# A change to a kernel

A Trainium2 kernel in Tile. Each change is traced through the code before it is run; then its result is given, and at the end why.

## The inputs

From the reference program:

~~~python
D_MODEL = 1024
BATCH = 1
SEQ = 512
DEPTH = 2
GRID_W = 64
CTX_LEN = 256
HEAD_DIM = 64
GROUP_WIDTH = D_MODEL // 4
MIX_WIDTH = 4 * GROUP_WIDTH
S5_WIDTH = GROUP_WIDTH
S5_CH = 16
S5_GROUPS = S5_WIDTH // S5_CH
S5_STATE = 64
NA_HEADS = GROUP_WIDTH // HEAD_DIM
NA_KR = 8
NA_KC = 16
GQA_Q_HEADS = GROUP_WIDTH // HEAD_DIM
GQA_KV_HEADS = max(GQA_Q_HEADS // 2, 1)
GQA_GROUP = GQA_Q_HEADS // GQA_KV_HEADS
GQA_BLOCK = 128
LRU_WIDTH = GROUP_WIDTH
LRU_BLOCKS = GROUP_WIDTH // HEAD_DIM
LRU_BLOCK_DIM = LRU_WIDTH // LRU_BLOCKS
LRU_CONV = 4
LRU_C = 8.0
D_FF = ((8 * D_MODEL // 3 + 127) // 128) * 128
FFN_RES = 0.5
ROPE_BASE = 10000.0
EPS = 1e-6
N_MOD = 9
IN_SPLITS = (S5_WIDTH,
             NA_HEADS * HEAD_DIM, NA_HEADS * HEAD_DIM, NA_HEADS * HEAD_DIM,
             GQA_Q_HEADS * HEAD_DIM, GQA_KV_HEADS * HEAD_DIM, GQA_KV_HEADS * HEAD_DIM,
             LRU_WIDTH, LRU_WIDTH)
IN_COLS = sum(IN_SPLITS)
~~~

The reference program's inputs, by name, type and shape:

~~~text
x: float32 [1, 512, 1024]
c: float32 [1, 1024]
ctx: float32 [1, 256, 1024]
c_ctx: float32 [1024]
w_ada: float32 [2, 1024, 9216]
b_ada: float32 [2, 9216]
g_ffn1: float32 [2, 1024]
w_ffn1_in: float32 [2, 1024, 5632]
w_ffn1_out: float32 [2, 2816, 1024]
g_mix: float32 [2, 1024]
w_in: float32 [2, 1024, 2048]
w_out: float32 [2, 1024, 1024]
s5_lambda_re: float32 [2, 2, 16, 64]
s5_lambda_im: float32 [2, 2, 16, 64]
s5_log_step: float32 [2, 2, 16]
s5_b_re: float32 [2, 2, 16, 64, 16]
s5_b_im: float32 [2, 2, 16, 64, 16]
s5_c_re: float32 [2, 2, 16, 16, 64]
s5_c_im: float32 [2, 2, 16, 16, 64]
s5_d: float32 [2, 256]
s5_w_glu: float32 [2, 256, 256]
na_rpb: float32 [2, 4, 15, 31]
gqa_q_norm: float32 [2, 64]
gqa_k_norm: float32 [2, 64]
lru_conv_w: float32 [2, 4, 256]
lru_conv_b: float32 [2, 256]
lru_w_a: float32 [2, 2, 4, 64, 64]
lru_b_a: float32 [2, 2, 256]
lru_w_x: float32 [2, 2, 4, 64, 64]
lru_b_x: float32 [2, 2, 256]
lru_lambda: float32 [2, 2, 256]
g_ffn2: float32 [2, 1024]
w_ffn2_in: float32 [2, 1024, 5632]
w_ffn2_out: float32 [2, 2816, 1024]
g_final: float32 [1024]
~~~

## The kernel

This version passes the check below. Parts that the changes do not touch are left out, as marked.

~~~python
import math
from contextlib import ExitStack, contextmanager
import numpy as np
import concourse.bass as bass
import concourse.tile as tile
from concourse import mybir
from concourse._compat import with_exitstack
F32 = mybir.dt.float32
F32R = mybir.dt.float32r
AF = mybir.ActivationFunctionType
ALU = mybir.AluOpType
P = 128
D = 1024
NT = D // P
TL = 512
TC = 256
TT = TL + TC
DFF = 2816
NFF = DFF // P
EPS = 1e-6
SLOTS = {"e": 8, "l": 12, "z": 5, "g": 16}
LOG2E = 1.0 / math.log(2.0)
LN2_1 = 0.693359375
LN2_2 = math.log(2.0) - LN2_1
ROUND = 12582912.0
FF = (5, 5, 4, 4, 4)
class Net:
    def __init__(self, ctx, tc, A, out):
        self.tc, self.nc, self.A, self.out = tc, tc.nc, A, out
        self.ctx = ctx
        ent = ctx.enter_context
        self.const = ent(tc.tile_pool(name="const", bufs=1))
        self.small = ent(tc.tile_pool(name="small", bufs=4))
        self.wraw = ent(tc.tile_pool(name="wraw", bufs=3))
        self.wb = ent(tc.tile_pool(name="wb", bufs=2))
        self.psb = ent(tc.tile_pool(name="psb", bufs=2, space=bass.MemoryType.PSUM))
        self.psm = ent(tc.tile_pool(name="psm", bufs=2, space=bass.MemoryType.PSUM))
        self.pool = ent(tc.tile_pool(name="p", bufs=1))
        self.dram = ent(tc.tile_pool(name="dram", bufs=1, space=bass.MemoryType.DRAM))
        self.uid = 0
    def t(self, tag, dt=F32):
        return self.pool.tile([P, TT + 2], dt, name=self.nm(tag), tag=tag, bufs=SLOTS[tag])
    def bank(self, name, tag="psm"):
        return self.psm.tile([P, 512], F32, name=self.nm(name), tag=tag)
    def nm(self, s):
        self.uid += 1
        return f"{s}_{self.uid}"
    def setup(self):
        nc, c = self.nc, self.const
        self.ident = c.tile([P, P], F32, name="ident")
        nc.scalar.dma_start(self.ident, self.A["k_ident"])
        self.ones = c.tile([P, 1], F32, name="ones")
        nc.vector.memset(self.ones, 1.0)
        self.R = c.tile([P, TT], F32, name="R")
        self.ssq = c.tile([P, TT], F32, name="ssq")
        self.mods = [c.tile([P, 72, 2], F32, name=f"mods{l}") for l in range(2)]
        self.cols = [c.tile([P, P], F32, name=f"cols{l}") for l in range(3)]
        self.cos, self.sin = (c.tile([P, TL], F32, name=x) for x in ("cos", "sin"))
        self.perm = c.tile([P, P], F32, name="perm")
        self.bones = c.tile([P, 2], F32, name="bones")
        self.row0 = {}
        n = 0
        for name, r in self.ROWS:
            self.row0[name] = n
            n += r
        self.row0["qk"] = n
        self.nrow = n + 2
        self.load_vectors(2)
        scale = self.ada_steps(0, 2, 2, tags="llllllllllllzzzz")
        raws = [[], []]
        for i, f in enumerate(scale):
            f(0)
            for j in range(6 * i, 6 * i + 6):
                if j < 12:
                    raws[j // 6].append(self.load_rows(j % 6, j // 6))
        self.load_vectors(0)
        for f in scale:
# ... lines 78 to 80 left out
        for j in range(NT):
            self.hg_tile(j, 0, None, gs, TT)
    def setup_rest(self):
        nc = self.nc
        for f in self.ada_steps(0, 0, 2, tags="l" * 16):
            f()
        for j in range(NT):
            self.hg_shift(j, 0, 0)
        self.rms_factor(TT)
        self.load_rpb()
        self.load_vectors(1)
        for t, s in ((self.cos, "k_cos"), (self.sin, "k_sin"), (self.perm, "k_perm"), (self.bones, "k_bones")):
            nc.gpsimd.dma_start(t, self.A[s])
    def load_rpb(self):
        nc = self.nc
        m = 2 * 4 * 15 * 31
        self.rpb = self.dram.tile([m + 128], F32, name="rpb")
        z = self.const.tile([1, 64], F32, name="zrow")
        nc.vector.memset(z, 0.0)
        nc.scalar.dma_start(self.rpb[0:64].unsqueeze(0), z)
        nc.scalar.dma_start(self.rpb[64 + m:128 + m].unsqueeze(0), z)
        nc.scalar.dma_start(self.rpb[64:64 + m].unsqueeze(0), self.A["na_rpb"].rearrange("l h a b -> (l h a b)").unsqueeze(0))
    ROWS = (("b_ada", 72), ("g_ffn1", 8), ("g_mix", 8), ("g_ffn2", 8), ("s5_d", 2), ("lru_conv_w", 8),
            ("lru_conv_b", 2), ("lru_b_a", 4), ("lru_b_x", 4), ("lru_lambda", 4))
    def load_vectors(self, l):
        nc, A, n = self.nc, self.A, self.nrow - 2
        pk = self.small.tile([P, P], F32, name=self.nm("pack"), tag="pack", bufs=2)
        if l < 2:
            for name, r in self.ROWS:
                src = A[name][l]
                if len(src.shape) == 2:
                    src = src.rearrange("a b -> (a b)")
                nc.gpsimd.dma_start(pk[self.row0[name]:self.row0[name] + r, :], src.rearrange("(a p) -> a p", p=P))
            for i, name in enumerate(("gqa_q_norm", "gqa_k_norm")):
                for hh in range(2):
                    nc.gpsimd.dma_start(pk[n + i:n + i + 1, hh * 64:hh * 64 + 64], A[name][l][None, :])
            nr = self.nrow
        else:
            nc.sync.dma_start(pk[0:8, :], A["c"][0].rearrange("(a p) -> a p", p=P))
            nc.sync.dma_start(pk[8:16, :], A["c_ctx"].rearrange("(a p) -> a p", p=P))
            nc.sync.dma_start(pk[16:24, :], A["g_final"].rearrange("(a p) -> a p", p=P))
            nr = 24
        ps = self.bank("pv", "pst")
        nc.tensor.transpose(ps[:, :nr], pk[:nr, :], self.ident[:nr, :nr])
        nc.vector.tensor_copy(self.cols[l][:, :nr], ps[:, :nr])
        if l == 2:
            self.s2 = self.const.tile([P, NT, 2], F32, name="s2")
            for i in range(2):
                nc.scalar.activation(self.s2[:, :, i], self.cols[2][:, 8 * i:8 * i + 8], AF.Silu)
    def col(self, l, name, i=0, n=1):
        o = self.row0[name] + i
        return self.cols[l][:, o:o + n]
    def load_rows(self, t, b):
        raw = self.t("g")
        src = self.A["x"][0, t * P:(t + 1) * P, :] if t < 4 else self.A["ctx"][0, (t - 4) * P:(t - 3) * P, :]
        self.nc.sync.dma_start(raw[:, :512], src[:, b * 512:(b + 1) * 512])
        return raw
    def transpose_rows(self, raws):
        nc = self.nc
        self.h = []
        for j in range(NT):
            ps = self.psb.tile([P, 1024], F32, name=self.nm("px"), tag="psb")
            for t in range(6):
                o = (j % 4) * P
                nc.tensor.transpose(ps[:, t * P:(t + 1) * P], raws[j // 4][t][:, o:o + P], self.ident)
            h = self.t("e")
            (nc.vector.tensor_copy if j % 2 else nc.scalar.copy)(h[:, :TT], ps[:, :TT])
            self.h.append(h)
    def park(self):
        self.hd = self.dram.tile([NT, P, TT], F32, name=self.nm("hd"))
        for j in range(NT):
            self.nc.sync.dma_start(self.hd[j], self.h[j][:, :TT])
    def unpark(self, j, nt):
        self.h[j] = self.t("e")
        self.nc.sync.dma_start(self.h[j][:, :nt], self.hd[j, :, :nt])
    def ada_steps(self, l, q0, nq, per=2, tags=None):
        nc = self.nc
        st = {}
        def load(k0):
            w = nq * 512
            m = min(per, 2048 // w)
            src = self.A["w_ada"][l, :, q0 * 512:q0 * 512 + w].rearrange("(k p) c -> p k c", p=P)
            for k in range(k0, k0 + per, m):
                if tags:
                    for i in range(k, k + m):
                        for q in range(nq):
                            st[i, q] = self.t(tags[i * nq + q])[:, :512]
                            nc.sync.dma_start(st[i, q], src[:, i, q * 512:(q + 1) * 512])
                else:
                    raw = self.wraw.tile([P, m, w], F32, name=self.nm("wa"), tag="wraw")
                    nc.sync.dma_start(raw, src[:, k:k + m, :])
                    for i in range(m):
                        for q in range(nq):
                            st[k + i, q] = raw[:, i, q * 512:(q + 1) * 512]
        def rows(k0, part=None):
            if part != 1:
                load(k0)
            if part == 0:
                return
            if k0 == 0:
                st["ps"] = self.bank("pa")
            ps = st["ps"]
            for k in range(k0, k0 + per):
                for q in range(nq):
                    nc.tensor.matmul(ps[32 * q:32 * q + 2, :], lhsT=self.s2[:, k, :], rhs=st[k, q],
                                     start=(k == 0), stop=(k == NT - 1))
            if k0 + per == NT:
                done()
        def done():
            ps, arow = st["ps"], self.t("z")[:, :512]
            nc.vector.memset(arow, 0.0)
            for q in range(nq):
                nc.scalar.copy(arow[32 * q:32 * q + 2, :], ps[32 * q:32 * q + 2, :])
            pt = self.bank("pt", "pst")
            for b in range(4):
                nc.tensor.transpose(pt[:, b * P:(b + 1) * P], arow[:, b * P:(b + 1) * P], self.ident)
            m, n, c = self.mods[l], 4 * nq, 4 * q0
            src = pt.rearrange("p (b q r) -> p q b r", b=4, q=4)[:, :nq, :, 0:2]
            bias = self.col(l, "b_ada", c, n).rearrange("p (q b) -> p q b", b=4).unsqueeze(3).to_broadcast([P, nq, 4, 2])
            nc.vector.tensor_tensor(m[:, c:c + n, :].rearrange("p (q b) r -> p q b r", b=4), src, bias, ALU.add)
        return [lambda part=None, k=k: rows(k, part) for k in range(0, NT, per)]
    def gain_scale(self, l, gname, mi):
        gs = self.small.tile([P, NT, 2], F32, name=self.nm("gs"), tag="gs", bufs=2)
        g = self.col(l, gname, 0, 8).unsqueeze(2).to_broadcast([P, NT, 2])
        self.nc.vector.scalar_tensor_tensor(gs, self.mods[l][:, 8 * mi:8 * mi + 8, :], 1.0, g, ALU.add, ALU.mult)
        return gs
    def gate(self, l, mi, f):
        gt = self.small.tile([P, NT, 2], F32, name=self.nm("gt"), tag="gt", bufs=2)
        self.nc.vector.tensor_scalar_mul(gt, self.mods[l][:, 8 * mi:8 * mi + 8, :], f)
        return gt
    def segs(self, nt):
        return ((0, TL, 0),) if nt == TL else ((0, TL, 0), (TL, TT, 1))
    def hg_shift(self, j, l, mi):
        h, lo = self.hg[j]
        sh = self.mods[l][:, 8 * mi + j, :]
        self.nc.scalar.copy(h[:, 0:2], sh)
        self.nc.vector.tensor_sub(lo[:, 0:2], sh, h[:, 0:2].bitcast(F32))
    def hg_tile(self, j, l, mi, gs, nt):
        nc = self.nc
        if j == 0:
            self.hg = []
        h, lo = self.t("g", F32R), self.t("g", F32R)
        self.hg.append((h, lo))
        if mi is not None:
            self.hg_shift(j, l, mi)
        for a, b, i in self.segs(nt):
            nc.scalar.activation(h[:, 2 + a:2 + b], self.h[j][:, a:b], AF.Copy, scale=gs[:, j, i:i + 1])
            nc.vector.scalar_tensor_tensor(lo[:, 2 + a:2 + b], self.h[j][:, a:b], gs[:, j, i:i + 1],
                                           h[:, 2 + a:2 + b].bitcast(F32), ALU.mult, ALU.subtract)
        self.sq_tile(j, nt)
    def sq_tile(self, j, nt):
        nc = self.nc
        if j == 0:
            nc.scalar.square(self.ssq[:, :nt], self.h[j][:, :nt])
        else:
            sq = self.small.tile([P, TT], F32, name=self.nm("sq"), tag="sq", bufs=2)
            nc.scalar.square(sq[:, :nt], self.h[j][:, :nt])
            nc.gpsimd.tensor_add(self.ssq[:, :nt], self.ssq[:, :nt], sq[:, :nt])
    def exp_small(self, pool, out, x):
        V, sh = self.nc.vector, list(out.shape)
        k, r, p = (pool.tile(sh, F32, name=self.nm(t), tag=t + str(sh[1]), bufs=1) for t in ("ex_k", "ex_r", "ex_p"))
        i = pool.tile(sh, mybir.dt.int32, name=self.nm("ex_i"), tag="ex_i" + str(sh[1]), bufs=1)
# ... lines 243 to 254 left out
    def rsqrt(self, r, src, scale):
        V, sh = self.nc.vector, list(r.shape)
        v, t = (self.small.tile([P, int(np.prod(sh[1:]))], F32, name=self.nm(x), tag=x + str(len(sh)), bufs=2) for x in ("rs_v", "rs_t"))
# ... lines 258 to 260 left out
        V.tensor_scalar(v, src, scale, EPS, ALU.mult, ALU.add)
        V.tensor_scalar(t.bitcast(I32), v.bitcast(I32), 1, None, ALU.logical_shift_right)
        V.tensor_scalar(r.bitcast(I32), t.bitcast(I32), -1.0, 1597463007.0, ALU.mult, ALU.add)
        for _ in range(3):
# ... lines 265 to 267 left out
    def rms_factor(self, nt):
# ... lines 269 to 273 left out
        r = self.small.tile([P, 8], F32, name=self.nm("r6"), tag="r6")
# ... lines 275 to 282 left out
    def wload(self, src, k0, kn, c0, cn=256):
        raw = self.wraw.tile([P, kn, cn], F32, name=self.nm("wr"), tag="wraw")
        self.nc.sync.dma_start(raw, src[k0 * P:(k0 + kn) * P, c0:c0 + cn].rearrange("(k p) c -> p k c", p=P))
        return raw
    def wsplit(self, raw, kn, o):
        nc = self.nc
        hi = self.wb.tile([P, 8, P], F32R, name=self.nm("wh"), tag="wh")
        lo = self.wb.tile([P, 8, P], F32R, name=self.nm("wl"), tag="wl")
        nc.scalar.copy(hi[:, :kn], raw[:, :, o:o + P])
        nc.vector.tensor_sub(lo[:, :kn], raw[:, :, o:o + P], hi[:, :kn].bitcast(F32))
        return hi, lo
    def mm(self, chunks, w, xs, kn):
        nc = self.nc
        hi, lo = w
        for k in range(kn):
            xh, xl = xs(k)
            for i, (wt, xt) in enumerate(((hi, xl), (lo, xh), (hi, xh))):
                for dst, (a, b) in chunks:
                    nc.tensor.matmul(dst, lhsT=wt[:, k, :], rhs=xt[:, a:b], start=(k == 0 and i == 0),
                                     stop=(k == kn - 1 and i == 2))
    def hgx(self, k):
        return self.hg[k]
    def in_tile(self, w, nt):
        ps = self.psb.tile([P, 1024], F32, name=self.nm("pi"), tag="psb")
        self.mm(self.in_chunks(ps, nt), w, self.hgx, NT)
        return ps
    def in_chunks(self, ps, nt):
        return (ps[:, 254:512], (0, 258)), (ps[:, 512:256 + nt], (258, nt + 2))
    def in_pair(self, wa, wb, nt, late):
        ps = [self.psb.tile([P, 1024], F32, name=self.nm("pi"), tag="psb") for _ in range(2)]
        for i in (1, 0):
            for p, w in zip(ps, (wa, wb)):
                self.mm(self.in_chunks(p, nt)[i:i + 1], w, self.hgx, NT)
            if i:
                late()
        return ps
    def ffn(self, l, w_in, w_out, gate, nt, finish, hooks=(), late=None):
        nc, tc = self.nc, self.tc
        hooks = list(hooks)
        raws = {}
        def pair(f):
            if f >= NFF:
                return
            raws[f] = (self.wload(w_in, 0, NT, f * P), self.wload(w_in, 0, NT, DFF + f * P))
        def ff_in(f):
# ... lines 328 to 336 left out
            bc = self.small.tile([P, 2], F32, name=self.nm("bc"), tag="bc")
# ... lines 338 to 348 left out
            nc.scalar.copy(uh[:, :nt], tb[:, :nt])
            nc.gpsimd.tensor_sub(ul[:, :nt], tb[:, :nt], uh[:, :nt].bitcast(F32))
            return uh, ul
        u = {0: ff_in(0)}
        f0 = 0
        for gi, fn in enumerate(FF):
            for f in range(f0, f0 + fn):
                if f + 1 < NFF:
                    u[f + 1] = ff_in(f + 1)
                if f == f0 + fn - 1:
                    raw = self.wload(w_out, f0, fn, 0)
                for hk in (hooks.pop(0) if hooks else ()):
                    hk()
            last = gi == len(FF) - 1
            if gi == 0:
                gate = gate()
            for j in range(NT):
# ... lines 366 to 368 left out
                ps = self.psb.tile([P, 1024], F32, name=self.nm("po"), tag="psb")
# ... lines 370 to 374 left out
            f0 += fn
        for hs in hooks:
            for hk in hs:
                hk()
    def residual(self, j, ps, gate, nt):
        for a, b, i in self.segs(nt):
            self.nc.vector.scalar_tensor_tensor(self.h[j][:, a:b], ps[:, a:b], gate[:, j, i:i + 1], self.h[j][:, a:b],
                                                ALU.mult, ALU.add)
    def final_tile(self, j):
        nc = self.nc
        self.sq_tile(j, TL)
        g = self.cols[2][:, 16 + j:17 + j]
        hs = self.small.tile([P, TT], F32, name=self.nm("hs"), tag="sq", bufs=2)
        nc.vector.tensor_scalar_mul(hs[:, :TL], self.h[j][:, :TL], g)
        ps = self.bank("pf", "pst")
        for i in range(4):
            nc.tensor.transpose(ps[:, i * P:(i + 1) * P], hs[:, i * P:(i + 1) * P], self.ident)
        for i in range(4):
            (nc.scalar.copy if i % 2 else nc.vector.tensor_copy)(self.tok[i][:, j * P:(j + 1) * P], ps[:, i * P:(i + 1) * P])
    def final(self):
# ... lines 395 to 398 left out
        r = self.small.tile([P, 8], F32, name=self.nm("r6"), tag="r6")
        self.rsqrt(r[:, :4], ps[:, :4], 1.0 / D)
        for i in range(4):
# ... lines 402 to 404 left out
            else:
                nc.vector.tensor_scalar_mul(t, t, r[:, i:i + 1])
            (nc.scalar if i % 2 else nc.sync).dma_start(self.out[0, i * P:(i + 1) * P, :], t)
LOG2PI = 1.0 / (2.0 * math.pi)
PI_1 = 6.28125
# ... lines 410 to 412 left out
AHEAD = 2000
GLU_AT = 8
UNITS = (3, 2)
SPLIT_AT = 6
MIX_AT = 2
class Mixer:
    def __init__(self, net, l, need_ctx):
        self.n, self.l, self.need_ctx = net, l, need_ctx
        self.nc, self.tc, self.A = net.nc, net.tc, net.A
        self.ntq = TT if need_ctx else TL
        self.Y = [None] * NT
        self.out = {}
        self.parts = {}
    def t(self, tag, dt=F32, w=TT):
        return self.n.t(tag, dt)[:, :w]
    def psb(self, name):
        return self.n.psb.tile([P, 1024], F32, name=self.n.nm(name), tag="psb")
    def small_t(self, w, tag, bufs=6):
        return self.n.small.tile([P, w], F32, name=self.n.nm(tag), tag=tag, bufs=bufs)
    def unit_t(self, tag, bufs=3):
        return self.X.tile([P, TT], F32, name=self.n.nm(tag), tag=tag, bufs=bufs)
    def run(self, w_in, w_out, gate, finish):
        n, nt = self.n, self.ntq
        self.w_in = w_in
        n.park()
        side = self.beside()
        for i, (jt, m, tag, way) in enumerate(self.TILES):
            if i % 2 == 0:
                with self.tc.high_priority(offset=AHEAD):
# ... lines 442 to 447 left out
        for _ in self.units:
            pass
        self.scratch(None)
        self.out_proj(w_out, gate, finish)
    def scratch(self, name):
        if hasattr(self, "X"):
            self.held.__exit__(None, None, None)
        if name:
            self.held = self.tc.tile_pool(name=self.n.nm(name), bufs=1, reuse_waits="tile")
            self.X = self.held.__enter__()
    TILES = ((0, 1, "e", 0), (1, 1, "e", 0), (12, 1, "e", 0), (13, 1, "e", 0), (8, 0, "e", 0), (9, 0, "e", 0),
             (10, 1, "e", 0), (11, 1, "e", 0), (14, 0, "e", 0), (15, 0, "e", 0), (2, 0, "l", -1), (3, 0, "l", -1),
             (4, 1, "l", 1), (5, 1, "l", 1), (6, 1, "l", 1), (7, 1, "l", 1))
    def beside(self):
        self.scratch("x5")
        lru, s5 = self.lru(), self.s5()
        self.units = self.attention()
        step = lambda g, k=1: lambda: [next(g) for _ in range(k)]
        side = {1: [self.s5_in], 2: [step(lru)], 3: [step(s5), step(lru)], 4: [step(s5), step(lru, 2)],
                5: [step(s5), step(lru)], 6: [step(s5), step(lru, 2)], 7: [step(s5), step(lru), self.gqa_norm],
                8: [step(s5), self.gqa_scale], 9: [step(s5), self.gqa_turn], 10: [step(s5), self.lru_gate],
                11: [step(s5), lambda: self.scratch("pp"), step(self.units)]}
        for i in range(12, 15):
            side[i] = [step(self.units, UNITS[self.l])]
        return side
    def evac(self, ps, nt, tag, way):
        n, nc = self.n, self.nc
        with self.tc.high_priority(offset=AHEAD):
            bc = n.small.tile([P, 2], F32, name=n.nm("bc"), tag="bc")
# ... lines 477 to 488 left out
    def split(self, src, nt, tag="l", slow=False):
        nc = self.nc
        hi, lo = self.t("l", F32R), self.t(tag, F32R)
        if slow:
            nc.gpsimd.tensor_scalar(hi[:, :nt], src[:, :nt], 1.0, None, ALU.mult)
        else:
            nc.scalar.copy(hi[:, :nt], src[:, :nt])
        (nc.gpsimd if slow else nc.vector).tensor_sub(lo[:, :nt], src[:, :nt], hi[:, :nt].bitcast(F32))
        return hi, lo
    def lru(self):
        n, nc, l, A = self.n, self.nc, self.l, self.A
        col = n.col
        wl = []
        for gi, w in enumerate((A["lru_w_a"], A["lru_w_x"])):
            t = self.t("l", w=512).rearrange("p (k c) -> p k c", c=P)
            nc.gpsimd.memset(t, 0.0)
            for b in range(2):
                src = bass.AP(w.tensor, w[l, 0, b].offset, [[64, 64], [8192, 4], [1, 64]])
                nc.sync.dma_start(t[64 * b:64 * b + 64, :, 64 * b:64 * b + 64], src)
            wl.append(t)
        cl = self.small_t(12, "lcl", 1)
        self.softplus_neg(cl[:, 0:4], col(l, "lru_lambda", 0, 4))
        nc.vector.tensor_scalar_mul(cl[:, 0:4], cl[:, 0:4], 0.5)
        nc.vector.tensor_scalar_mul(cl[:, 4:8], cl[:, 0:4], -1.0)
        hb = self.small_t(8, "lhb", 1)
        for gi, bn in enumerate(("lru_b_a", "lru_b_x")):
            nc.vector.tensor_scalar_mul(hb[:, 4 * gi:4 * gi + 4], col(l, bn, 0, 4), 0.5)
        self.hl = []
        for ct in range(2):
# ... lines 518 to 526 left out
            for dr in range(2):
                k = dr * 2 + ct
                r, i = [], []
                for gi, out in enumerate((r, i)):
                    o = self.t("l")
                    for a, b, _ in n.segs(TT):
# ... lines 533 to 559 left out
    def lru_gate(self):
        nc, nt = self.nc, self.ntq
        for ct in range(2):
            g, y = self.out[14 + ct], self.t("z")
            nc.scalar.activation(g[:, :nt], g[:, :nt], AF.Gelu_apprx_tanh)
            nc.gpsimd.tensor_mul(y[:, :nt], self.hl[ct][:, :nt], g[:, :nt])
            self.Y[6 + ct] = y
# ... lines 567 to 585 left out
    def scores(self, dst, q, k, a, b):
        kh, kl = k
        self.nc.tensor.matmul(dst, lhsT=q, rhs=kl[:, a:b], start=True, stop=False)
        self.nc.tensor.matmul(dst, lhsT=q, rhs=kh[:, a:b], start=False, stop=True)
    def transposed(self, dst, blocks, scalar):
        n, nc = self.n, self.nc
        ps = n.bank("pt", "pst")
        for i, blk in enumerate(blocks):
            nc.tensor.transpose(ps[:, i * P:(i + 1) * P], blk, n.ident)
        w = len(blocks) * P
        (nc.scalar.copy if scalar else nc.vector.tensor_copy)(dst, ps[:, :w])
# ... lines 597 to 616 left out
    def group(self, units, done):
# ... lines 618 to 620 left out
        for u, (score, blocks, vs) in enumerate(units):
            def first(u=u, score=score):
                if u == 0:
                    st["sm"] = self.small_t(8, "sm", 3)
                st[u] = score(st["sm"][:, u:u + 1])
            def second(u=u, blocks=blocks):
                p = st[u]
                pt = self.unit_t("PT")
                h = (blocks + 1) // 2 if blocks > 4 else blocks
                for c, b in enumerate(range(0, blocks, h)):
                    self.transposed(pt[:, b * P:(b + h) * P], [p[:, i * P:(i + 1) * P] for i in range(b, b + h)], (c + u) % 2)
                st[u] = pt
            def third(u=u, vs=vs, blocks=blocks):
                if u == 0:
                    st["o"] = self.n.bank("po")
                for i in range(blocks):
                    self.nc.tensor.matmul(st["o"][:, u * 64:u * 64 + 64], lhsT=st[u][:, i * P:(i + 1) * P], rhs=vs(i),
                                          start=(i == 0), stop=(i == blocks - 1))
                if u == m - 1:
                    done(self.normalised(st["o"], st["sm"], m))
            out.append((first, second, third))
        return out
    def normalised(self, o, sm, m):
        n, nc = self.n, self.nc
        rs = self.small_t(8, "rs", 2)
        nc.vector.reciprocal(rs[:, :m], sm[:, :m])
        yt = self.t("e", w=512)
        nc.vector.tensor_tensor(yt[:, :64 * m].rearrange("p (m c) -> p m c", c=64), o[:, :64 * m].rearrange("p (m c) -> p m c", c=64),
                                rs[:, :m].unsqueeze(2).to_broadcast([P, m, 64]), ALU.mult)
        ps = n.bank("py", "pst")
        for i in range(m // 2):
            nc.tensor.transpose(ps[:, i * P:(i + 1) * P], yt[:, i * P:(i + 1) * P], n.ident)
        return ps
    def ctx_units(self, qs, ks, vs, y):
        nc = self.nc
        units = []
        for u in range(4):
            qi, hh = u // 2, u % 2
            def score(acc, qi=qi, hh=hh):
                ps = self.psb("pc")
                self.scores(ps[:, :TC], qs(hh)[:, TL + qi * P:TL + (qi + 1) * P], ks(hh), TL, TT)
                mx = self.small_t(1, "mx")
                nc.vector.tensor_reduce(mx, ps[:, :TC], mybir.AxisListType.X, ALU.max, negate=True)
                p = self.unit_t("P")
                nc.scalar.activation(p[:, :TC], ps[:, :TC], AF.Exp, bias=mx, accum_out=acc)
                return p
            units.append((score, 2, lambda i, hh=hh: vs(i, hh)))
        return self.group(units, lambda ps: nc.scalar.copy(y()[:, TL:TT], ps[:, :TC]))
    def gqa_norm(self):
# ... lines 670 to 675 left out
        r = n.small.tile([P, 3, 6, 2], F32, name=n.nm("rq"), tag="rq", bufs=1)
        for i, (src, m) in enumerate(zip(self.gts, self.nts)):
# ... lines 678 to 696 left out
    def gqa_scale(self):
        n, nc = self.n, self.nc
        for i, (src, m) in enumerate(zip(self.gts, self.nts)):
            g = n.col(self.l, "qk", 1) if i == 2 else self.gq
            for a, b, _ in n.segs(m):
                pb = n.bank("pb", "pst")
                for o in range(a, b, P):
                    nc.tensor.matmul(pb[:, o - a:o - a + P], lhsT=self.rx[i][:, o:o + P], rhs=n.ident, start=True, stop=True)
                nc.vector.scalar_tensor_tensor(src[:, a:b], src[:, a:b], g, pb[:, :b - a], ALU.mult, ALU.mult)
    def gqa_turn(self):
        n, nc = self.n, self.nc
        for src in self.gts:
            pr = n.bank("pr", "pst")
            nc.tensor.matmul(pr, lhsT=n.perm, rhs=src[:, :TL], start=True, stop=True)
            tmp = self.t("l")
            nc.vector.tensor_mul(tmp[:, :TL], pr, n.sin)
            nc.gpsimd.tensor_mul(src[:, :TL], src[:, :TL], n.cos)
            nc.gpsimd.tensor_add(src[:, :TL], src[:, :TL], tmp[:, :TL])
    def stack_q(self, src, nt, scale=1.0, tag="g"):
        nc, out = self.nc, []
        for hh in range(2):
            a, b = 64 * hh, 64 - 64 * hh
            q = self.n.t(tag, F32R)
            nc.scalar.activation(q[a:a + 64, :nt], src[a:a + 64, :nt], AF.Copy, scale=scale)
            nc.vector.scalar_tensor_tensor(q[b:b + 64, :nt], src[a:a + 64, :nt], scale, q[a:a + 64, :nt].bitcast(F32),
                                           ALU.mult, ALU.subtract)
            out.append(q)
        return out
    def stack_k(self, src, hh, tag="g"):
        nc = self.nc
        a, b = 64 * hh, 64 - 64 * hh
        kh, kl = self.n.t(tag, F32R), self.n.t(tag, F32R)
        nc.scalar.copy(kh[a:a + 64, :TT], src[a:a + 64, :])
        nc.vector.tensor_sub(kl[a:a + 64, :TT], src[a:a + 64, :], kh[a:a + 64, :TT].bitcast(F32))
        for k in (kh, kl):
            nc.gpsimd.dma_start(k[b:b + 64, :TT], k[a:a + 64, :TT])
        return kh, kl
    def stack_ks(self, src):
        nc = self.nc
        kh, kl, kh2, kl2 = (self.n.t("g", F32R) for _ in range(4))
        nc.scalar.copy(kh[:, :TT], src)
        nc.vector.tensor_sub(kl[:, :TT], src, kh[:, :TT].bitcast(F32))
        for k, k2 in ((kh, kh2), (kl, kl2)):
            for a in (0, 64):
                nc.gpsimd.dma_start(k2[a:a + 64, :TT], k[64:128, :TT])
            nc.gpsimd.dma_start(k[64:128, :TT], k[0:64, :TT])
        return (kh, kl), (kh2, kl2)
    def gqa(self, kv):
        n, nc, nt = self.n, self.nc, self.ntq
        keep = {}
        tag = "g" if kv else "e"
        def keys():
            keep["k"] = self.stack_k(self.gts[2], kv, tag)
            self.Y[4 + kv] = self.t("l")
        def queries():
            keep["q"] = self.stack_q(self.gts[kv], nt, tag=tag)
        def v(kt, hh=0):
            return self.gv[:, kt * P + kv * 64:kt * P + kv * 64 + 64]
        units = []
        for u in range(8):
            qi, hh = u // 2, u % 2
            def score(acc, qi=qi, hh=hh):
                ps = self.psb("ps")
                for a, b, _ in n.segs(TT):
                    self.scores(ps[:, a:b], keep["q"][hh][:, qi * P:(qi + 1) * P], keep["k"], a, b)
                mx = self.small_t(1, "mx")
                nc.vector.tensor_reduce(mx, ps[:, :TT], mybir.AxisListType.X, ALU.max, negate=True)
                p = self.unit_t("P")
                nc.scalar.activation(p, ps[:, :TT], AF.Exp, bias=mx, accum_out=acc)
                return p
# ... lines 767 to 773 left out
    MV = (2, 1, 1, 0)
    def na_gather(self, head):
        nc, d = self.nc, self.n.rpb
        g = self.t("e")
        rows = g[:, :384].rearrange("(c r) x -> r c x", r=8)
        for rq in range(8):
            src = bass.AP(d.tensor, d.offset + 64 + ((self.l * 4 + head) * 15 + 7 - rq) * 31 - 16, [[1, 16], [31, 8], [1, 48]])
            nc.sync.dma_start(rows[rq].rearrange("c (k m) -> c k m", k=8), src)
        return g[:, :384].rearrange("p (k m) -> p k m", k=8)
    def na_bias(self, gs, v):
        G = self.nc.gpsimd
        bt = [self.t("e", w=512) for _ in range(2)]
        m0 = (16, 8, 0)[v]
        for hh in range(2):
            G.memset(bt[hh][:, 256:512], 0.0)
            G.tensor_add(bt[hh][:, :256].rearrange("p (m k) -> p m k", k=8), gs[hh][:, :, m0:m0 + 32].rearrange("p k m -> p m k"),
                         self.mask[:, v * 256:v * 256 + 256].rearrange("p (m k) -> p m k", k=8))
        return bt
    def na(self, ht):
        n, nc, nt = self.n, self.nc, self.ntq
        keep = {}
        offs = [64 * i for i in range(7)] + [TL, TL + P]
        def bias():
            if ht == 0:
                self.mask = self.t("e")
                nc.sync.dma_start(self.mask, self.A["k_mask"].rearrange("p v k -> p (v k)"))
            keep["gs"] = [self.na_gather(2 * ht + hh) for hh in range(2)]
        def keys():
            keep["k"] = self.stack_ks(self.out[4 + ht])
        def queries():
            keep["q"] = self.stack_q(self.out[2 + ht], nt, 0.125)
        def values():
            v = self.out[6 + ht]
            keep["v"] = [self.t("l") for _ in range(2)]
            for i in range(3):
                self.transposed(keep["v"][i // 2][:, i % 2 * 384:i % 2 * 384 + 384], [v[:, o:o + P] for o in offs[3 * i:3 * i + 3]], i % 2)
        def v_at(i, hh):
            return keep["v"][i // 6][:, i % 6 * P + 64 * hh:i % 6 * P + 64 * hh + 64]
        units = []
        for u in range(8):
            qi, hh = u // 2, u % 2
            def score(acc, qi=qi, hh=hh):
                if qi != 2 and hh == 0:
                    keep["b"] = self.na_bias(keep["gs"], self.MV[qi])
# ... lines 818 to 829 left out
        def y():
            if self.Y[2 + ht] is None:
                self.Y[2 + ht] = self.t("l")
            return self.Y[2 + ht]
        def done(ps):
            nc.scalar.copy(y()[:, :TL].rearrange("p (r c) -> p r c", r=8), by_columns(ps, -1))
# ... lines 836 to 839 left out
    def s5_in(self):
        n, nc = self.n, self.nc
        self.ud = n.dram.tile([16, 16, 8, P], F32, name=n.nm("s5u"))
        for i in range(2):
            for hf in range(2):
                usc = self.t("z", w=512)
                v = [list(x) for x in usc.ap]
                for c0, a, b in ((32, 0, TL), (0, TL, TT), (96, TL, TT)):
                    out = bass.AP(usc.tensor, usc.offset + 3 * P + c0, [v[0], [1, (b - a) // 8], [-P, 4]])
                    nc.scalar.copy(out, self.out[i][:, a:b].rearrange("p (c s) -> p c s", s=8)[:, :, 4 * hf:4 * hf + 4])
                nc.sync.dma_start(self.ud[8 * i:8 * i + 8, :, 4 - 4 * hf:8 - 4 * hf].rearrange("g h s c -> (g h) (s c)"), usc)
    def s5(self):
        n, nc, co, X = self.n, self.nc, self.n.s5c[self.l], self.X
        V, G = nc.vector, nc.gpsimd
        self.yd = n.dram.tile([16, 16, 8, 96], F32, name=n.nm("s5y"))
        nch = 96 if self.need_ctx else 64
        def x(shape, tag, bufs):
            return X.tile(shape, F32, name=n.nm(tag), tag=tag, bufs=bufs)
        def first(pr):
            g0 = 2 * pr
            U, T = x([P, 2, P], "U", 2), x([P, 2, P], "T", 2)
# ... lines 861 to 864 left out
            for d in range(2):
# ... lines 866 to 868 left out
                C, S = tab[:, 0], tab[:, 1]
# ... lines 870 to 892 left out
        def second(g0, U, T, Gs, Ws):
# ... lines 894 to 903 left out
            Y = x([P, 2, 96], "Y", 2)
# ... lines 905 to 919 left out
        n, nc, l, nt = self.n, self.nc, self.l, self.ntq
# ... lines 921 to 939 left out
    ORDER = (6, 7, 0, 1, 4, 5, 2, 3)
    def part(self, k):
        self.parts[k] = self.split(self.Y[k], self.ntq, "l" if k in (4, 5, 2) else "z", k in self.ORDER[:4])
    def out_proj(self, w_out, gate, finish):
        n, nt = self.n, self.ntq
# ... lines 945 to 961 left out
def mixed(units, more):
    for i, u in enumerate(more):
        units.insert(MIX_AT + 1 + 2 * i, u)
    return units
def rev(ap):
    (p, (st, cnt)) = [list(x) for x in ap.ap]
    return bass.AP(ap.tensor, ap.offset + (cnt - 1) * st, [p, [-st, cnt]])
def by_columns(ap, way):
    st = [list(x) for x in ap.ap]
    return bass.AP(ap.tensor, ap.offset + (504 if way < 0 else 0), [st[0], [1, 8], [8 * way, 64]])
def tables():
# ... lines 973 to 975 left out
    for nme, pos in (("r", t // 64), ("c", t % 64)):
        ang[nme] = (pos.astype(np.float32)[None, :] * f[:, None]).astype(np.float32)
    a64 = np.concatenate([ang["r"], ang["r"], ang["c"], ang["c"]])
    a = np.concatenate([a64, a64])
# ... lines 980 to 988 left out
    mask = np.zeros((P, 3, 32, 8), np.float32)
    for v, (c0, w0) in enumerate(((0, 0), (16, 8), (48, 32))):
        for g in range(16):
            cs = min(max(c0 + 15 - g - 8, 0), 48)
# ... lines 993 to 1006 left out
class S5Coef:
    def __init__(self, net, l):
        self.n, self.l = net, l
        self.nc, self.tc, self.A = net.nc, net.tc, net.A
        d = net.dram
        self.wd = d.tile([P, 16, 2, 2, P], F32, name=f"s5w{l}")
        self.tab = d.tile([P, 16, 2, 2 * NC5], F32, name=f"s5tab{l}")
        self.kk = d.tile([16, 16, 240], F32, name=f"s5k{l}")
        self.td = d.tile([P, 16, P], F32, name=f"s5td{l}")
    def steps(self):
        pool = lambda x: self.tc.tile_pool(name=self.n.nm(x), bufs=1, reuse_waits="tile")
        def first():
            self.pa, self.pw = pool("s5a"), pool("s5b")
            self.Z, self.W = self.pa.__enter__(), self.pw.__enter__()
            self.base()
        def second():
            self.tables()
            self.pw.__exit__(None, None, None)
            self.pw = pool("s5c")
            self.W = self.pw.__enter__()
        def last():
            self.toeplitz()
            self.pw.__exit__(None, None, None)
            self.pa.__exit__(None, None, None)
        st = [first, second, lambda: self.load(0)]
        for d in range(2):
            st.append(lambda d=d: self.bc(d))
            w = [lambda g=g: self.weights(g) for g in range(16 * d, 16 * d + 16, 2)]
            st += w[:5] + ([lambda: self.load(1)] if d == 0 else []) + w[5:]
        return st + [last]
    def s(self, tag, w=32):
        return self.W.tile([P, w], F32, name=self.n.nm(tag), tag=tag)
    def base(self):
        n, nc, A, l = self.n, self.nc, self.A, self.l
        V = nc.vector
        if not hasattr(n, "sgn"):
            n.sgn = n.const.tile([P, 1], F32, name="sgn")
            nc.scalar.dma_start(n.sgn, A["k_sgn"])
            n.halfpi = n.const.tile([P, 1], F32, name="halfpi")
            V.memset(n.halfpi, math.pi / 2)
        sgn = n.sgn
        lrow = self.s("lrow", 256)
        for i, src in enumerate((A["s5_lambda_re"], A["s5_lambda_im"])):
            for k in range(2):
                nc.scalar.dma_start(lrow[:32, i * P + 64 * k:i * P + 64 * k + 64], src[l].rearrange("d g p -> (d g) p"))
# ... lines 1052 to 1070 left out
        ab = self.s("ab")
        V.tensor_scalar(ab, x, -1.0, None, ALU.mult)
        V.tensor_max(ab, ab, x)
        nc.scalar.activation(self.us, x, AF.Sin)
# ... lines 1075 to 1093 left out
        self.fr, self.fi = (self.Z.tile([P, 32], F32, name=n.nm(x_), tag=x_) for x_ in ("frz", "fiz"))
        V.tensor_copy(self.fr, fr)
        V.tensor_scalar(self.fi, fi, sgn, -1.0, ALU.mult, ALU.mult)
        AR, AI = (self.Z.tile([P, 9, 32], F32, name=n.nm(x_), tag=x_) for x_ in ("AR", "AI"))
# ... lines 1098 to 1115 left out
        self.rho = n.const.tile([P, 32], F32, name=f"rho{l}")
        V.tensor_mul(self.rho, t, t)
    def load(self, d):
        n, nc, A, l = self.n, self.nc, self.A, self.l
        self.B = [self.s("B0", 256), self.s("B1", 256)]
        for i, src in enumerate((A["s5_b_re"], A["s5_b_im"])):
            s = src[l, d].rearrange("g p h -> p g h")
            for b, o in ((0, 64 * i), (1, 64 - 64 * i)):
                nc.scalar.dma_start(self.B[b][o:o + 64].rearrange("p (g h) -> p g h", h=16), s)
        if d == 0:
            dc, self.skip = self.s("dc", 16), self.W.tile([P, 16, 16], F32, name=n.nm("skip"), tag="skip")[:16]
# ... lines 1127 to 1130 left out
        for hf in range(2):
            for i, src in enumerate((A["s5_c_re"], A["s5_c_im"])):
                s = src[l, d, 8 * hf:8 * hf + 8].rearrange("g h p -> (g h) p")
                nc.scalar.dma_start(self.row[hf][:, 64 * i:64 * i + 64], s)
                nc.scalar.dma_start(self.row[hf][:, 192 - 64 * i:256 - 64 * i], s)
    def bc(self, d):
        n, nc = self.n, self.nc
        V = nc.vector
        def t(tag):
            return self.W.tile([P, 16, 16], F32, name=n.nm(tag), tag=tag)
        B = [b.rearrange("p (g h) -> p g h", h=16) for b in self.B]
# ... lines 1142 to 1155 left out
    def tables(self):
        n, nc = self.n, self.nc
        V, G = nc.vector, nc.gpsimd
        pc, ps_ = (self.W.tile([P, 7, 16], F32, name=n.nm(x), tag=x) for x in ("pwc", "pws"))
# ... lines 1160 to 1165 left out
        def square(c1, s1, c0, s0):
            V.tensor_mul(t, s0, s0)
            V.scalar_tensor_tensor(s1, s0, 2.0, c0, ALU.mult, ALU.mult)
            V.tensor_mul(c1, c0, c0)
            V.tensor_sub(c1, c1, t)
# ... lines 1171 to 1176 left out
        for g in range(0, 16, 4):
            tb = [self.W.tile([P, 4, NC5], F32, name=n.nm(x), tag=x) for x in ("tbc", "tbs", "tbt")]
            C, S, T = tb
# ... lines 1180 to 1194 left out
            N = self.W.tile([P, 4, NC5], F32, name=n.nm("tbn"), tag="tbn")
            G.tensor_scalar_mul(N, S, -1.0)
            pair = lambda z: z.rearrange("p (a b) c -> p a (b c)", b=2)
            for d in range(2):
                k = 8 * d + g // 2
                for ri in range(2):
                    dst = self.tab[64 * ri:64 * ri + 64, k:k + 2]
                    hp = slice(64 * d, 64 * d + 64)
                    nc.sync.dma_start(dst[:, :, 0, :], pair(C[hp]))
                    nc.sync.dma_start(dst[:, :, 1, :], pair((S if ri else N)[hp]))
    def weights(self, g0):
        n, nc = self.n, self.nc
        G = nc.gpsimd
# ... lines 1208 to 1211 left out
        def t(tag):
            return self.W.tile([P, 2, P], F32, name=n.nm(tag), tag=tag)
        T = t("wt")
        def powers(M, s0, step):
            v = [list(x) for x in M.ap]
            return bass.AP(M.tensor, M.offset + s0 * 32 + g0, [v[0], [1, 2], [32 * step, 8], [0, 16]])
        def combine(out, src, s0, step):
            a, b = (z[:, gl:gl + 2].unsqueeze(2).to_broadcast(sh) for z in src)
            G.tensor_mul(w4(T), powers(self.AI, s0, step), b)
            G.tensor_mul(w4(out), powers(self.AR, s0, step), a)
            G.tensor_add(out, out, T)
        W = t("ww0")
# ... lines 1224 to 1234 left out
        if g0 == 0:
            self.K = self.W.tile([P, 32, 16], F32, name=n.nm("K"), tag="K")
# ... lines 1237 to 1239 left out
        wt = self.W.tile([P, 256], F32, name=n.nm("wtr"), tag="wtr")
        nc.scalar.copy(wt, ps[:, 0:256])
        nc.vector.tensor_copy(self.K[:, g0:g0 + 2].rearrange("p g h -> p (g h)"), ps[:, 256:288])
        nc.sync.dma_start(self.wd[:, g0 // 2, 0].rearrange("p g c -> p (g c)"), wt)
        CW = t("ww1")
        combine(CW, self.CC, 1 if d == 0 else 8, 1 if d == 0 else -1)
        nc.sync.dma_start(self.wd[:, g0 // 2, 1], CW)
    def toeplitz(self):
        nc, K = self.nc, self.K
        nc.vector.tensor_add(K[0:16, 0:16], K[0:16, 0:16], K[0:16, 16:32])
        nc.vector.tensor_add(K[0:16, 0:16], K[0:16, 0:16], self.skip)
        for d in range(2):
            for s in range(d, 8):
                o = (7 + s if d == 0 else 7 - s) * 16
                nc.sync.dma_start(self.kk[:, :, o:o + 16].rearrange("g h x -> h g x"), K[16 * s:16 * s + 16, 16 * d:16 * d + 16])
        kk = self.kk
        for s in range(8):
            src = bass.AP(kk.tensor, kk.offset + 16 * s, [[240, 16], [3840, 16], [1, P]])
            nc.scalar.dma_start(self.td[16 * s:16 * s + 16], src)
def spread(hooks, steps):
    ends = [sum(FF[:i + 1]) - 1 for i in range(len(FF))]
    free = [f for f in range(NFF) if f not in ends]
    two = max(0, len(steps) - len(free))
    for i, s in enumerate(steps):
        hooks[free[i // 2 if i < 2 * two else i - two]].append(s)
@with_exitstack
def body(ctx: ExitStack, tc: tile.TileContext, A, out):
    n = Net(ctx, tc, A, out)
    n.setup()
    n.s5c = [S5Coef(n, l) for l in range(2)]
    for l in range(2):
        last = l == 1
        hooks = [[] for _ in range(NFF)]
        if l == 0:
            spread(hooks, [s for q in (4, 8, 12, 16) for s in n.ada_steps(0, q, 4 if q < 16 else 2)])
        for i, st in enumerate(n.s5c[l].steps()):
            hooks[1 + i * 20 // 23].append(st)
        st = {}
        def fin(j, l=l, key="mix", gname="g_mix", m=3, nt=TT):
            if j == 0:
                st[key] = n.gain_scale(l, gname, m + 1)
            n.hg_tile(j, l, m, st[key], nt)
        n.ffn(l, A["w_ffn1_in"][l], A["w_ffn1_out"][l], lambda: n.gate(l, 2, 0.5), TT, fin, hooks,
              None if l else n.setup_rest)
        n.rms_factor(TT)
        nt = TL if last else TT
        mx = Mixer(n, l, not last)
        mx.run(A["w_in"][l], A["w_out"][l], n.gate(l, 5, 1.0), lambda j: fin(j, l, "ffn2", "g_ffn2", 6, nt))
        n.rms_factor(nt)
        hooks = [[] for _ in range(NFF)]
        if not last:
            spread(hooks, [s for q in (0, 4, 8, 12, 16) for s in n.ada_steps(1, q, 4 if q < 16 else 2)])
        if last:
            tok = ctx.enter_context(tc.tile_pool(name="tok", bufs=1, reuse_waits="tile"))
            n.tok = [tok.tile([P, D], F32, name=f"tok{i}") for i in range(4)]
        end = n.final_tile if last else lambda j: fin(j, 1, "ffn1", "g_ffn1", 0, TT)
        n.ffn(l, A["w_ffn2_in"][l], A["w_ffn2_out"][l], lambda: n.gate(l, 8, 0.5), nt, end, hooks)
        if not last:
            n.rms_factor(TT)
    n.final()
_INS = ["x", "c", "ctx", "c_ctx", "w_ada", "b_ada", "g_ffn1", "w_ffn1_in", "w_ffn1_out", "g_mix", "w_in", "w_out",
        "s5_lambda_re", "s5_lambda_im", "s5_log_step", "s5_b_re", "s5_b_im", "s5_c_re", "s5_c_im", "s5_d", "s5_w_glu",
        "na_rpb", "gqa_q_norm", "gqa_k_norm", "lru_conv_w", "lru_conv_b", "lru_w_a", "lru_b_a", "lru_w_x", "lru_b_x",
        "lru_lambda", "g_ffn2", "w_ffn2_in", "w_ffn2_out", "g_final"]
def kernel(**inputs):
    import concourse.bacc as bacc
# ... lines 1306 to 1309 left out
    arrays, A = {}, {}
    for name, a in given.items():
        arrays[f"in_{name}_dram"] = a
        A[name] = nc.dram_tensor(f"in_{name}_dram", a.shape, mybir.dt.from_np(a.dtype), kind="ExternalInput").ap()
    out = nc.dram_tensor("out_0_dram", (1, TL, D), F32, kind="ExternalOutput").ap()
# ... lines 1315 to 1319 left out
~~~

## The check

Each version is built for the chip and then run in the instruction-level simulator with its race detector on. The run must end, and the outputs must be finite and agree with the reference within bounds. A version can fail by a data race, a semaphore race, a deadlock, NaN or inf, wrong values, a read of memory that it has not written, or a refusal by the build. The simulator fills memory that was never written with NaN and refuses most reads of bytes that still belong to an earlier tile. Tile gives a tile its slot at its first write; tiles of one tag take their slots in the order in which the code first writes them, while other ready work may be reordered; a deadlock over slots is found when the kernel is built.

## Change 1, to the kernel above

~~~diff
--- before.py
+++ after.py
@@ -90,7 +90,7 @@
         self.load_rpb()
         self.load_vectors(1)
         for t, s in ((self.cos, "k_cos"), (self.sin, "k_sin"), (self.perm, "k_perm"), (self.bones, "k_bones")):
-            nc.gpsimd.dma_start(t, self.A[s])
+            nc.sync.dma_start(t, self.A[s])
     def load_rpb(self):
         nc = self.nc
         m = 2 * 4 * 15 * 31
@@ -104,21 +104,22 @@
             ("lru_conv_b", 2), ("lru_b_a", 4), ("lru_b_x", 4), ("lru_lambda", 4))
     def load_vectors(self, l):
         nc, A, n = self.nc, self.A, self.nrow - 2
+        q = nc.sync if l else nc.gpsimd
         pk = self.small.tile([P, P], F32, name=self.nm("pack"), tag="pack", bufs=2)
         if l < 2:
             for name, r in self.ROWS:
                 src = A[name][l]
                 if len(src.shape) == 2:
                     src = src.rearrange("a b -> (a b)")
-                nc.gpsimd.dma_start(pk[self.row0[name]:self.row0[name] + r, :], src.rearrange("(a p) -> a p", p=P))
+                q.dma_start(pk[self.row0[name]:self.row0[name] + r, :], src.rearrange("(a p) -> a p", p=P))
             for i, name in enumerate(("gqa_q_norm", "gqa_k_norm")):
                 for hh in range(2):
-                    nc.gpsimd.dma_start(pk[n + i:n + i + 1, hh * 64:hh * 64 + 64], A[name][l][None, :])
+                    q.dma_start(pk[n + i:n + i + 1, hh * 64:hh * 64 + 64], A[name][l][None, :])
             nr = self.nrow
         else:
-            nc.sync.dma_start(pk[0:8, :], A["c"][0].rearrange("(a p) -> a p", p=P))
-            nc.sync.dma_start(pk[8:16, :], A["c_ctx"].rearrange("(a p) -> a p", p=P))
-            nc.sync.dma_start(pk[16:24, :], A["g_final"].rearrange("(a p) -> a p", p=P))
+            q.dma_start(pk[0:8, :], A["c"][0].rearrange("(a p) -> a p", p=P))
+            q.dma_start(pk[8:16, :], A["c_ctx"].rearrange("(a p) -> a p", p=P))
+            q.dma_start(pk[16:24, :], A["g_final"].rearrange("(a p) -> a p", p=P))
             nr = 24
         ps = self.bank("pv", "pst")
         nc.tensor.transpose(ps[:, :nr], pk[:nr, :], self.ident[:nr, :nr])
@@ -146,6 +147,7 @@
             h = self.t("e")
             (nc.vector.tensor_copy if j % 2 else nc.scalar.copy)(h[:, :TT], ps[:, :TT])
             self.h.append(h)
+            self.sq_tile(j, TT)
     def park(self):
         self.hd = self.dram.tile([NT, P, TT], F32, name=self.nm("hd"))
         for j in range(NT):
@@ -227,7 +229,8 @@
             nc.scalar.activation(h[:, 2 + a:2 + b], self.h[j][:, a:b], AF.Copy, scale=gs[:, j, i:i + 1])
             nc.vector.scalar_tensor_tensor(lo[:, 2 + a:2 + b], self.h[j][:, a:b], gs[:, j, i:i + 1],
                                            h[:, 2 + a:2 + b].bitcast(F32), ALU.mult, ALU.subtract)
-        self.sq_tile(j, nt)
+        if mi is not None:
+            self.sq_tile(j, nt)
     def sq_tile(self, j, nt):
         nc = self.nc
         if j == 0:
@@ -1256,9 +1259,9 @@
         for s in range(8):
             src = bass.AP(kk.tensor, kk.offset + 16 * s, [[240, 16], [3840, 16], [1, P]])
             nc.scalar.dma_start(self.td[16 * s:16 * s + 16], src)
-def spread(hooks, steps):
+def spread(hooks, steps, first=0):
     ends = [sum(FF[:i + 1]) - 1 for i in range(len(FF))]
-    free = [f for f in range(NFF) if f not in ends]
+    free = [f for f in range(first, NFF) if f not in ends]
     two = max(0, len(steps) - len(free))
     for i, s in enumerate(steps):
         hooks[free[i // 2 if i < 2 * two else i - two]].append(s)
@@ -1271,7 +1274,9 @@
         last = l == 1
         hooks = [[] for _ in range(NFF)]
         if l == 0:
-            spread(hooks, [s for q in (4, 8, 12, 16) for s in n.ada_steps(0, q, 4 if q < 16 else 2)])
+            for i, f in enumerate(n.ada_steps(0, 4, 4)):
+                hooks[2 + i // 2].append(f)
+            spread(hooks, [s for q in (8, 12, 16) for s in n.ada_steps(0, q, 4 if q < 16 else 2)], 5)
         for i, st in enumerate(n.s5c[l].steps()):
             hooks[1 + i * 20 // 23].append(st)
         st = {}
~~~

### Trace

**1. The hunks, in order.**
- `setup_rest`: the loads of `cos`, `sin`, `perm`, `bones` (pool `const`, bufs=1) move from `nc.gpsimd` to `nc.sync`.
- `load_vectors`: `q = nc.sync if l else nc.gpsimd`. l=0 stays on gpsimd, l=1 moves to sync, l=2 was already on sync. It touches `pk` (tag `pack`, bufs=2).
- `transpose_rows`: adds `self.sq_tile(j, TT)` after `self.h.append(h)`. It touches `ssq`, tag `sq` (bufs=2), and reads `h` (tag `e`).
- `hg_tile`: `sq_tile` runs only when `mi is not None`.
- `spread`: new argument `first=0`, used as the start of the `free` range.
- `body`, l=0: the four steps of q=4 go to `hooks[2 + i // 2]`, and q=8, 12, 16 are spread from 5. It touches tags `wraw` (bufs=3), `psm` (2), `pst` (2), `z` (5), and `mods0`.

**2. Constants on sync.** Each is `nc.sync.dma_start(t, self.A[s])` into an SBUF tile of its own. The Trainium skill's DMA page limits casting and accumulation to the GpSimd queue, so the question is whether any of these loads casts. The tiles are F32. The array `a` behind cos and sin is built with `astype(np.float32)`, while the end of `tables` is left out, so the dtype of `k_perm` and `k_bones` is not visible. `k_mask`, built from `np.zeros(..., np.float32)`, already goes through `nc.sync` into an F32 tile. Nothing printed makes the four a cast. These const tiles have one slot each and no earlier owner, and the printed readers (`gqa_turn` for `cos`, `sin`, `perm`) come in the mixer, after the writes. Tile derives the waits from the tile accesses, whichever queue issues.

**3. `load_vectors(1)` on sync.** Row counts: 72+8+8+8+2+8+2+4+4+4 = 120, so `nrow` = 122 and `n` = 120. The writes are rows 0:120, then row 120 and row 121 in two 64-column halves. The transpose reads `pk[:122, :]`, all of it written. For l=0 the same writes remain on gpsimd. For l=2, rows 0:24 are written and read.
Can the sync queue block itself on the slot? The calls run 2, 0, 1 over two slots. The third `pk` needs the release of the first, whose reader is the transpose after `load_vectors(2)`. That transpose needs `ident` (scalar queue) and three sync DMAs issued much earlier. No later sync DMA feeds it, so there is no cycle. The extra small DMAs cost time only.
The partial writes on separate DMA engines finish in any order. They touch disjoint bytes, and the transpose waits for each.

**4. `sq_tile` in `transpose_rows`.** Does `self.h[j]` exist at the call? `self.h = []`, then `self.h.append(h)`, then `self.sq_tile(j, TT)`: for j=0 the list has one entry, and for j=7 it has eight.
- j=0: `nc.scalar.square(self.ssq[:, :nt], self.h[j][:, :nt])` writes all 768 columns.
- j=1: `sq` slot A, then `gpsimd.tensor_add` into `ssq`.
- j=3: `sq` needs slot A again and waits for the add of j=1.
- j=7: the last add.

`h[:, :TT]` is written in full by the copy of `ps[:, :TT]`, six blocks of 128. The reads are ordered behind that copy, on VectorE for odd j and ScalarE for even j. The engines are legal: ScalarE reads SBUF and writes SBUF, and the add touches no PSUM.
Could the adds wait on something behind them? Earlier gpsimd work includes the DMAs of `load_vectors(0)`, which fill the second `pack` slot, never used before. They wait on nothing later. ScalarE waits only for adds whose inputs are already produced. No loop of waits forms.

**5. Is the sum complete and counted once?** The printed call with `mi` None is `self.hg_tile(j, 0, None, gs, TT)` in `setup`, which now skips the squares. The call to `transpose_rows` lies in the left-out lines 78 to 80, between the loads of `raws` and that loop. It must precede it, since `hg_tile` reads `self.h[j]` and `transpose_rows` is the printed creator of that list. The values in `h` are the same at both places: `hg_tile` writes only `h` of tag `g` and `lo`, not `self.h[j]`. So `ssq` holds the same eight squares in the same order j=0..7. `rms_factor(TT)` in `setup_rest` comes after them. Its inside is partly left out, but its input is unchanged.

**6. A zero `mi`.** Does `if mi is not None` drop the squares for `fin(j, 1, "ffn1", "g_ffn1", 0, TT)`? There m = 0, and `0 is not None` is true, so `sq_tile` runs. m = 3 and m = 6 run too. `final_tile` calls `self.sq_tile(j, TL)` itself. Every later `rms_factor` has fresh squares.

**7. Where the ada steps land.** `ends` = 4, 9, 13, 17, 21. Before: 16 steps over 17 free places, `two` = 0. q=4 sat at 0, 1, 2, 3; q=8 at 5, 6, 7, 8; q=12 at 10, 11, 12, 14; q=16 at 15, 16, 18, 19. After: q=4 has i = 0..3, giving 2, 2, 3, 3. The rest is 12 steps over free = 5,6,7,8,10,11,12,14,15,16,18,19,20 (13 places), with `two` = 0, giving the same places as before. The layer-0 second ffn uses `first=0` and is unchanged: 20 steps over 17 places, `two` = 3.
Order inside q=4: hooks[2] runs k0=0 then 2, hooks[3] runs 4 then 6. `k0 == 0` creates `st["ps"]` first, and `k0 + per == NT` calls `done` at f=3, as before.

**8. Readers of those mods.** q=4, nq=4 gives c=16, n=16, columns 16:32. `gate(l, 2, 0.5)` reads 16:24 and is called under `if gi == 0` after f=0..4, past f=3. `hg_shift` with mi=3 reads 24:32 in the last group. The scale with mi=4 reads 32:40, written by q=8 at f=8. All are written before being read.

**9. `wraw` with two steps back to back.** w = 2048, m = min(2, 1) = 1, so each step takes two tiles of 8 KiB and hooks[2] takes four in a row. Suppose a prefetched pair holds two of the three slots (the call of `pair` is left out). The first ada tile takes the third. The second waits for the four matmuls of k=0, which need only the first tile and `s2`. Then k=1, 2, 3 follow likewise. The matmuls of k never need tile k+1, and TensorE meets them in k order, so the rotation advances even with one slot. A held pair is not needed by these matmuls, so it does not close a cycle. No slot grows: 8 KiB stays the maximum.

**10. PSUM and `z`.** `st["ps"]` now holds a `psm` bank from f=2 to f=3 instead of f=0 to f=3, a shorter hold that leaves the other bank to the S5 hooks. The S5 steps are 23, at `1 + i * 20 // 23`: 1, 1, 2, 3, and so on. They are appended after the ada steps, as before. The accumulation uses `start=(k == 0)` on partitions 32q:32q+2, a different quadrant for each q. The Trainium skill's PSUM page says groups in different quadrants of one bank are independent, so the four open groups do not clear each other's bits. `arow` (tag `z`) is still taken at f=3, in the same order.

**11. Weighing.** No fault was found. The riskiest new access is the earlier write of `ssq` in `transpose_rows`. It is closed by `self.h.append(h)` just before it, and by `if mi is not None`, which lets m=0 through. The tightest wait is the `wraw` rotation in hooks[2], closed by matmuls that read one tile at a time. What remains is the unseen dtype of the tables now on sync. The forecast is that the version passes.

Verdict before the run: it passes the check (chance of passing: 93 in 100).

### Result

The version passed the check.

## Why change 1 passed

A near version read memory that it had not written, or went out of bounds:

~~~text
RuntimeError: Attempt to read data for sbuf tensor mods0_84 (id: 10) accessed memory that's uninitialized
~~~

From that version to this one:

~~~diff
--- before.py
+++ after.py
@@ -1275,5 +1275,7 @@
         hooks = [[] for _ in range(NFF)]
         if l == 0:
-            spread(hooks, [s for q in (4, 8, 12, 16) for s in n.ada_steps(0, q, 4 if q < 16 else 2)], 2)
+            for i, f in enumerate(n.ada_steps(0, 4, 4)):
+                hooks[2 + i // 2].append(f)
+            spread(hooks, [s for q in (8, 12, 16) for s in n.ada_steps(0, q, 4 if q < 16 else 2)], 5)
         for i, st in enumerate(n.s5c[l].steps()):
             hooks[1 + i * 20 // 23].append(st)
~~~

The tightest ordering is between the layer-0 `ada_steps(0, 4, 4)` and the gate. Their `done` writes columns 16:32 of `mods[0]`. `gate(l, 2, 0.5)` reads columns 16:24, called under `if gi == 0` once the hooks of f=0..4 have run, since `FF[0]` is 5. The rule, from the code: all four steps must be traced by f=4, and place 4 is excluded by `ends`.

The passing version appends them with `hooks[2 + i // 2].append(f)`, so they sit at 2, 2, 3, 3 and `done` runs at f=3.

The near version spread all 16 steps from 2. That leaves 15 free places (2, 3, 5, ...), so `two` is 1 and the first four steps land at 2, 2, 3, 5. The fourth, whose `k0 + per == NT` calls `done`, is traced after the gate has read `mods0`. This matches "sbuf tensor mods0_84 ... accessed memory that's uninitialized"; the message names no instruction, so the gate's multiply is the likely reader.

The other steps keep their old places from 5 on, so columns 32:48 are complete at f=8. The moved squares hold too: `self.sq_tile(j, TT)` follows `self.h.append(h)`, and `if mi is not None` still admits `mi` = 0.

On a chip. No chip run of this version is shown, and a pass in the simulator leaves that open.

The trace in hindsight. The forecast was right. Steps 7 and 8 decided it: q=4 at 2, 2, 3, 3, `done` at f=3, and the gate after f=4. Step 8 wrote out exactly the margin that the near version lost. Step 5 rested on the left-out lines 78 to 80 for the place of `transpose_rows`, and step 9 supposed where `pair` is called. Step 2 left the dtype of `k_perm` and `k_bones` open; the build accepted those loads on the sync queue, which settles that doubt for this kernel.

To carry over. When steps that fill a buffer are moved to later hook places, list every place by hand, skipped ones included, and check that the step which finally writes comes before the first reader in code order.
